# A change to a kernel

A Trainium2 kernel in raw Bass. Each change is traced through the code before it is run; then its result is given, and at the end why.

## The inputs

From the reference program:

~~~python
D_MODEL = 1024
BATCH = 1
SEQ = 512
DEPTH = 1
HEAD_DIM = 64
A_HEADS = 8
A_KV = 2
A_GROUP = A_HEADS // A_KV
A_WINDOW = 128
B_HEADS = 8
B_KV = 2
B_GROUP = B_HEADS // B_KV
CMP_LEN = 32
CMP_STRIDE = 16
CMP_HIDDEN = 256
SLC_LEN = 64
SLC_TOPK = 16
B_WINDOW = 512
Q_BLOCK = 128
REL_BUCKETS = 32
REL_MAX_EXACT = 16
REL_MAX_DIST = 128
PEER_HEADS = 8
PEER_KEYS = 128
PEER_EXPERTS = PEER_KEYS * PEER_KEYS
PEER_QDIM = 256
PEER_HALF = PEER_QDIM // 2
PEER_TOPK = 16
PEER_CHUNK = 128
PLE_DIM = 256
EPS = 1e-6
A_QW = A_HEADS * HEAD_DIM
A_KVW = A_KV * HEAD_DIM
B_QW = B_HEADS * HEAD_DIM
B_KVW = B_KV * HEAD_DIM
IN_SPLIT_SIZES = (A_QW, A_KVW, A_KVW, B_QW, B_KVW, B_KVW, B_KVW, B_KVW, B_KVW, B_KVW, 3 * B_HEADS, 2 * D_MODEL)
IN_COLS = sum(IN_SPLIT_SIZES)
kernel_name = "hybrid_swa_nsa_peer_block"
_drawn_inputs = setup_inputs
def setup_inputs(seed: int = 0) -> dict:
    key = jax.random.key(seed)
    ks = jax.random.split(key, 32)
    f32 = jnp.float32
    def nrm(k, shape, scale):
        return jax.random.normal(k, shape, f32) * scale
    L, D = DEPTH, D_MODEL
    return {
        'x': nrm(ks[0], (BATCH, SEQ, D), 1.0),
        'p': nrm(ks[1], (DEPTH, BATCH, SEQ, PLE_DIM), 1.0),
        'g_mix': 1.0 + nrm(ks[2], (L, D), 0.05),
        'w_in': nrm(ks[3], (L, D, IN_COLS), D ** -0.5),
        'a_sink': nrm(ks[4], (L, A_KV, A_GROUP), 0.5),
        'rel_bias': nrm(ks[5], (REL_BUCKETS, A_HEADS + B_HEADS), 0.5),
        'cmp_pos': nrm(ks[6], (L, CMP_LEN, HEAD_DIM), 0.1),
        'cmp_k_w1': nrm(ks[7], (L, CMP_LEN * HEAD_DIM, CMP_HIDDEN), (CMP_LEN * HEAD_DIM) ** -0.5),
        'cmp_k_w2': nrm(ks[8], (L, CMP_HIDDEN, HEAD_DIM), CMP_HIDDEN ** -0.5),
        'cmp_v_w1': nrm(ks[9], (L, CMP_LEN * HEAD_DIM, CMP_HIDDEN), (CMP_LEN * HEAD_DIM) ** -0.5),
        'cmp_v_w2': nrm(ks[10], (L, CMP_HIDDEN, HEAD_DIM), CMP_HIDDEN ** -0.5),
        'w_up_a': nrm(ks[11], (L, A_QW, D), A_QW ** -0.5),
        'w_up_b': nrm(ks[12], (L, B_QW, D), B_QW ** -0.5),
        'w_o': nrm(ks[13], (L, D, D), D ** -0.5),
        'g_ffn': 1.0 + nrm(ks[14], (L, D), 0.05),
        'peer_wq': nrm(ks[15], (L, D, PEER_HEADS * PEER_QDIM), D ** -0.5),
        'peer_k1': nrm(ks[16], (L, PEER_KEYS, PEER_HALF), PEER_HALF ** -0.5),
        'peer_k2': nrm(ks[17], (L, PEER_KEYS, PEER_HALF), PEER_HALF ** -0.5),
        'peer_u': nrm(ks[18], (L, PEER_EXPERTS, D), D ** -0.5),
        'peer_v': nrm(ks[19], (L, PEER_EXPERTS, D), 0.5),
        'g_ple': 1.0 + nrm(ks[20], (L, D), 0.05),
        'w_ple_gate': nrm(ks[21], (L, D, D), D ** -0.5),
        'w_ple': nrm(ks[22], (L, PLE_DIM, D), PLE_DIM ** -0.5),
        'g_final': 1.0 + nrm(ks[23], (D,), 0.05),
    }
def setup_inputs(seed=0):
    import zlib
    import numpy as np
    out = dict(_drawn_inputs(seed))
    spreads = {}
    factors = {'a_sink': 6.374, 'g_ple': 6.548}
    for name, (base, spread) in spreads.items():
        noise = np.random.default_rng([zlib.crc32(name.encode()), seed]).standard_normal(out[name].shape)
        drawn = base * np.exp(spread * noise) if base else spread * noise
        out[name] = __import__('jax').numpy.asarray(drawn.astype(out[name].dtype))
    for name, factor in factors.items():
        out[name] = (out[name] * factor).astype(out[name].dtype)
    return out
~~~

## The kernel

This version passes the check below. Parts that the changes do not touch are left out, as marked.

~~~python
import math
from contextlib import ExitStack
import numpy as np
import concourse.bass as bass
from concourse import mybir
D = 1024
S = 512
P = 128
TILES = S // P
KC = D // P
HALF = 512
DH = 64
# ... lines 13 to 16 left out
CMP_LEN, CMP_STRIDE, CMP_HID = 32, 16, 256
NCMP = S // CMP_STRIDE - CMP_LEN // CMP_STRIDE + 1
LPAIR = CMP_LEN // 2
PK = 128
PH = 8
TK = 16
COLS = PH * TK
PLE = 256
EPS = 1e-6
NEG = -1e30
# ... lines 27 to 53 left out
SLOTS = 8
NG = 2
DT = (TILES - NG) * P
CHUNKS = PK
SRING = 4
WGRP = 4
# ... lines 60 to 67 stand in the diff
DOT_OF_STEP = [-(-TOP_SPAN * s // TOP_UNITS) + 2 for s in range(TOP_UNITS)]
CHAINS = 6
LATE = 4
HT = 2 * P
# ... lines 72 to 85 left out
def build(nc, a, out):
    f32, i32, u32 = mybir.dt.float32, mybir.dt.int32, mybir.dt.uint32
    ALU, ACT, AX = mybir.AluOpType, mybir.ActivationFunctionType, mybir.AxisListType
    V, T, A, G = nc.vector, nc.tensor, nc.scalar, nc.gpsimd
    ctx = ExitStack()
    with ctx:
        def sb(name, shape, dt=f32):
            return ctx.enter_context(nc.sbuf_tensor(name, shape, dt))
        def sem(name):
            return ctx.enter_context(nc.semaphore(name))
        ident = sb("ident", [P, P])
        iota = sb("iota", [P, P])
        small = sb("small", [P, 8 + 8 + CMP_LEN + 8 + 256 + 256])
        gmix, gple = small[:, 0:8], small[:, 8:16]
        posT = small[:, 16:48]
# ... lines 101 to 106 stand in the diff
        dots = sb("dots", [P, NG, COLS])
        wts = sb("wts", [P, NG, COLS])
# ... lines 109 to 111 left out
        late_gelu = sb("late_gelu", [P, LATE, DT])
        ARENA = 50176
        ar = sb("arena", [P, ARENA])
        def place(start, shape, dt=None):
            n = int(np.prod(shape))
            assert start + n <= ARENA, (start, shape)
# ... lines 118 to 122 left out
            if len(shape) == 3:
                v = v.rearrange("p (a b c) -> p a b c", a=shape[0], b=shape[1])
            return v, start + n
        XS, ODD, SRG = 40960, 45056, 46080
# ... lines 127 to 133 left out
        early, _ = place(SL, [TILES, D])
        slots = [place(SL + i * D, [D])[0] for i in range(SLOTS - 2)] + [xs[:, t, :] for t in range(NG, TILES)]
# ... lines 136 to 143 stand in the diff
        at = 0
        hT, at = place(at, [KC, S])
# ... lines 146 to 167 left out
        mixed, _ = place(0, [CHUNKS, DT])
# ... lines 169 to 195 left out
        h2T1, h2e = place(H2, [KC, HT])
# ... lines 197 to 200 left out
        esel, ra = place(ra, [PH, TK])
        gdif, ra = place(ra, [TILES, COLS])
        gsum, ra = place(ra, [PH])
        grec, ra = place(ra, [PH])
        first, ra = place(ra, [2, COLS])
        second, ra = place(ra, [2, COLS])
        gateD, ra = place(ra, [2, COLS])
        assert ra == 120 * DT
        pickT, _ = place(ODD, [4, DT])
# ... lines 210 to 215 stand in the diff
        gfin, ta = place(ta, [D])
        tT, ta = place(ta, [2, KC, P])
        tsig, ta = place(ta, [2, D])
        tjunk, ta = place(ta, [D])
        assert ta <= 68 * DT
        hot, hot_end = place(cme, [S + P])
        assert hot_end <= SL
        hot = hot[0:BUCKETS + 1, :]
        psum = ctx.enter_context(nc.psum_tensor("psum", [P, 8, HALF], f32))
# ... lines 225 to 237 stand in the diff
        consts_loaded = sem("consts_loaded")
        rel_loaded = sem("rel_loaded")
# ... lines 240 to 288 left out
        matches_found = sem("matches_found")
        matches_numbered = sem("matches_numbered")
# ... lines 291 to 296 stand in the diff
        rows_back = sem("rows_back")
        stream_loaded = [sem(f"stream_loaded{i}") for i in range(SRING)]
        split_ready = sem("split_ready")
        dense_gates_ready = sem("dense_gates_ready")
        picks_turned = sem("picks_turned")
        picks_out = sem("picks_out")
        dense_scores = sem("dense_scores")
        dense_gelu = sem("dense_gelu")
        hot1_ready = sem("hot1_ready")
        hot2_apart = sem("hot2_apart")
        hot2_gated = sem("hot2_gated")
        mix_made = sem("mix_made")
        mix_applied = sem("mix_applied")
        mix_copied = sem("mix_copied")
# ... lines 311 to 330 left out
        SWA, SLC, WIN, CMP = range(4)
# ... lines 332 to 398 left out
        def _(sp):
            for t in range(TILES):
                sp.dma_start(xs[:, t, :], a["x"][t * P:(t + 1) * P, :]).then_inc(x_loaded[t], 16)
            sp.dma_start(small[:, :], a["small"]).then_inc(consts_loaded, 16)
            sp.dma_start(relb[0:BUCKETS, :], a["rel_bias"]).then_inc(rel_loaded, 16)
            sp.dma_start(hot[:, :], a["hot"]).then_inc(rel_loaded, 16)
            for b in range(NBLK):
# ... lines 406 to 420 left out
                if b == B_WQ0 + RING:
                    sp.wait_ge(wo_added, 2 * NG)
                    for t in range(NG):
                        sp.dma_start(xdram[t, :, :], xs[:, t, :]).then_inc(rows_stashed, 16)
                if b == B_WQ1 + RING - 1:
                    sp.wait_ge(wo_added, 2 * TILES)
                    for t in range(NG, TILES):
                        sp.dma_start(xdram[t, :, :], xs[:, t, :]).then_inc(rows_stashed, 16)
            for i in range(2 * CHUNKS):
# ... lines 430 to 435 left out
                if i == CHUNKS + SRING - 1:
                    sp.wait_ge(mix_made, WG)
                    for t in range(NG):
                        sp.dma_start(xs[:, t, :], xdram[t, :, :]).then_inc(rows_back, 16)
                if i == CHUNKS + FIRST_TAIL:
                    sp.wait_ge(row_used, low_slots)
# ... lines 442 to 464 left out
        def _(pool):
            G.memset(epsc[:, :], EPS).then_inc(pool_consts_set, 1)
            G.iota(iota[:, :], pattern=[[1, P]], base=0, channel_multiplier=0,
                   allow_small_or_imprecise_dtypes=True).then_inc(pool_consts_set, 1)
            G.memset(ident[:, :], 0.0).then_inc(pool_consts_set, 1)
            G.memset(cmask, 0.0).then_inc(pool_consts_set, 1)
            pool.wait_ge(pool_consts_set, 4)
            G.affine_select(out=ident[:, :], in_=ident[:, :], compare_op=ALU.not_equal, fill=1.0, base=0,
                            pattern=[[-1, P]], channel_multiplier=1).then_inc(pool_consts_set, 1)
            G.affine_select(out=cmask, in_=cmask, compare_op=ALU.is_ge, fill=NEG, base=-(CMP_LEN - 1),
                            pattern=[[P, TILES], [-CMP_STRIDE, NCMP]], channel_multiplier=1).then_inc(pool_consts_set, 1)
            for i, (n, rh, br) in enumerate(BATCH):
                w = NCMP if br == CMP else P * len(key_tiles(n, br))
                pool.wait_ge(scale_ready, i + 1)
                for r in range(REP):
# ... lines 480 to 487 stand in the diff
                    pool.wait_ge(experts_known, 1)
                if n == 4 * 8:
                    pool.wait_ge(experts_known, 2)
                if n == COLS // 2:
                    pool.wait_ge(experts_known, 3)
                if n == COLS:
                    pool.wait_ge(experts_known, 4)
# ... lines 495 to 507 stand in the diff
                    pool.wait_ge(experts_known, 3)
                if t == 2:
# ... lines 510 to 513 left out
                G.tensor_copy(idxf, idxu[t % 2]).then_inc(numbers_step, 1)
                pool.wait_ge(numbers_step, steps + 1)
                i4 = idxf.rearrange("p (h s) k -> p h s k", s=2)
                G.tensor_scalar(i4[:, :, 0, :], i4[:, :, 0, :], float(PK), None, ALU.mult).then_inc(numbers_step, 1)
                pool.wait_ge(numbers_step, steps + 2)
                off = 0
                for a0, na, b0, b1 in LOW_RUNS + HIGH_RUNS:
                    nb = b1 - b0
                    d = cidx[:, :, off:off + na * nb].rearrange("p h (x y) -> p h x y", x=na)
                    last = G.tensor_tensor(d, i4[:, :, 0, a0:a0 + na].unsqueeze(3).broadcast_to([P, PH, na, nb]),
                                           i4[:, :, 1, b0:b1].unsqueeze(2).broadcast_to([P, PH, na, nb]), ALU.add)
                    off += na * nb
                last.then_inc(numbers_made, 1)
            def number_matches(t, c):
                h0, h1, k0, n = chain(c)
                eq = matches(t, c)
                pool.wait_ge(numbers_made, t)
                pool.wait_ge(matches_found, CHAINS * (t - 1) + c + 1)
# ... lines 532 to 545 stand in the diff
                        apply_late(FIRST_MIX + step - 1)
                        if step == WG:
                            for c in range(FIRST_MIX + WG, CHUNKS):
                                apply_late(c)
                for t in range(1, TILES):
                    step = FIRST_STEP[t]
                    after_low, after_high = [DOT_OF_STEP[step + x] + SLOTS for x in (2, 3)]
                    if n == (SLOTS - 1 if t == 1 else DOT_OF_STEP[step - 1] + SLOTS):
# ... lines 554 to 559 left out
        def _(act):
            nac = [0]
            def after(ins):
                nac[0] += 1
                ins.then_inc(act_step, 1)
                act.wait_ge(act_step, nac[0])
# ... lines 566 to 568 left out
            def first_root(t):
                A.activation(stat[:, 4 + t:5 + t], stat[:, t:t + 1], ACT.Sqrt, scale=1.0 / D,
                             bias=epsc[:, :]).then_inc(rms_ready, 1)
# ... lines 572 to 582 left out
            for k in range(KC):
                act.wait_ge(rows_turned, k + 1)
                A.activation(hT[:, k, :], ps[k][:, :], ACT.Copy, scale=gmix[:, k:k + 1]).then_inc(hT_ready, 1)
            for j in range(11):
                act.wait_ge(proj_ready, j + 1)
                q = j < 4 or 5 <= j < 9
                A.activation(qk[:, j, :], ps[j % 8], ACT.Copy, scale=SCALE if q else 1.0).then_inc(proj_out, 1)
            for t in range(TILES):
                act.wait_ge(proj_ready, ZT + t + 1)
                A.activation(vn[:, t, :], ps[(ZT + t) % 8][:, 0:NAT_COLS], ACT.Copy).then_inc(proj_out, 1)
# ... lines 593 to 601 left out
            def pt_evac(i):
                n, rh, br = BATCH[i]
                rowsn = NCMP if br == CMP else P
                for q in range(PAIRS[i], PAIRS[i + 1]):
                    if q % 2 == 0:
# ... lines 607 to 609 left out
                        A.activation(pts[0:rowsn, q % 4, :], ps[5 + q % 2][0:rowsn, :], ACT.Copy).then_inc(turned_out_act, 1)
            for i in range(len(BATCH) + 2):
                if i >= 2:
                    pt_evac(i - 2)
                if i < len(BATCH):
# ... lines 615 to 619 left out
                    for r in range(REP):
                        last = A.activation(sw[:, i % 3, r, 0:w], sw[:, i % 3, r, 0:w], ACT.Exp,
                                            bias=nm[:, i, r:r + 1], accum_out=den[:, i, r:r + 1])
                    last.then_inc(exp_ready, 1)
                    if i % 2:
                        m, j = divmod(i // 2, 2)
                        act.wait_ge(gate_made, i // 2 + 1)
                        A.activation(gz[:, :, m, j * HT:(j + 1) * HT], ps[4].rearrange("p (h n) -> p h n", h=2),
                                     ACT.Copy).then_inc(gate_out, 1)
            act.wait_ge(gate_out, 2 * KC)
            for h in range(2):
                for m in range(0, KC, 2):
                    A.activation(gz[:, h, m:m + 2, :], gz[:, h, m:m + 2, :], ACT.Sigmoid).then_inc(gate_sig, 1)
            def peer_norm(t0, t1):
                for t in range(t0, t1):
                    act.wait_ge(wo_added, 2 * t + 2)
                    norm_rows(t, 8, hn)
                    A.activation(stat[:, 12 + t:13 + t], stat[:, 8 + t:9 + t], ACT.Sqrt, scale=1.0 / D,
                                 bias=epsc[:, :]).then_inc(rms_ready, 1)
            def turned_evac(h2T, h):
                for b in range(4):
                    act.wait_ge(rows_turned, KC + 4 * h + b + 1)
                    A.activation(h2T[:, 2 * b:2 * b + 2, :], ps[4 * h + b].rearrange("p (a b) -> p a b", a=2),
                                 ACT.Copy).then_inc(hT_ready, 1)
            def query_evac(h, p):
                act.wait_ge(query_ready, PH * h + p + 1)
                A.activation(qT[:, 2 * p:2 * p + 2, :], ps[4 + p % 2].rearrange("p (a b) -> p a b", a=2),
                             ACT.Copy).then_inc(query_out, 1)
            def score_evac(h, p):
                act.wait_ge(keyscores_ready, PH * h + p + 1)
                for t in range(2):
                    A.activation(s12[2 * h + t][:, 2 * p:2 * p + 2, :],
                                 ps[6 + p % 2][:, t * 2 * PK:(t + 1) * 2 * PK].rearrange("p (a b) -> p a b", a=2),
                                 ACT.Copy).then_inc(keyscores_out, 1)
# ... lines 654 to 659 left out
            def gate_exp(t):
                act.wait_ge(gate_args_ready, t + 1)
                A.activation(gdif[:, t, :], gdif[:, t, :], ACT.Exp).then_inc(gate_exps_ready, 1)
            def tail_norm(o):
                t = ORDER[o]
                act.wait_ge(sum_out, o + 1)
                A.activation(tjunk, xs[:, t, :], ACT.Square, accum_out=stat[:, 16 + t:17 + t]).then_inc(tail_rms, 1)
                act.wait_ge(tail_rms, 2 * o + 1)
                A.activation(stat[:, 32 + t:33 + t], stat[:, 16 + t:17 + t], ACT.Sqrt, scale=1.0 / D, bias=epsc[:, :]).then_inc(tail_rms, 1)
            def tail_gate(o):
                t = ORDER[o]
                act.wait_ge(tail_rrms, o + 1)
                for c in range(2):
                    act.wait_ge(tail_gate_made, 2 * o + c + 1)
                    A.activation(tsig[:, o % 2, c * HALF:(c + 1) * HALF], ps[TURN_BANK[o] + c], ACT.Sigmoid,
                                 scale=stat[:, 36 + t:37 + t]).then_inc(tail_gate_ready, 1)
            def tail_last_norm(o):
                t = ORDER[o]
                act.wait_ge(tail_added, o + 1)
                A.activation(tjunk, xs[:, t, :], ACT.Square, accum_out=stat[:, 20 + t:21 + t]).then_inc(final_rms, 1)
                act.wait_ge(final_rms, 2 * o + 1)
                A.activation(stat[:, 40 + t:41 + t], stat[:, 20 + t:21 + t], ACT.Sqrt, scale=1.0 / D, bias=epsc[:, :]).then_inc(final_rms, 1)
            def tail_last_in_halves():
# ... lines 683 to 685 left out
                for c in range(2):
                    half = slice(c * HALF, (c + 1) * HALF)
                    act.wait_ge(tail_gate_made, 2 * o + c + 1)
                    A.activation(tsig[:, o % 2, half], ps[TURN_BANK[o] + c], ACT.Sigmoid,
                                 scale=stat[:, 36 + t:37 + t]).then_inc(tail_gate_ready, 1)
# ... lines 691 to 693 left out
                    A.activation(tjunk[:, half], xs[:, t, half], ACT.Square,
                                 accum_out=stat[:, 48 + c:49 + c]).then_inc(final_rms, 1)
                    act.wait_ge(final_rms, 2 * o + 2 * c + 1)
                    if c == 0:
                        A.activation(stat[:, 50:51], stat[:, 48:49], ACT.Identity, scale=1.0 / D,
                                     bias=epsc[:, :]).then_inc(final_rms, 1)
                    else:
                        A.activation(stat[:, 40 + t:41 + t], stat[:, 49:50], ACT.Sqrt, scale=1.0 / D,
                                     bias=stat[:, 50:51]).then_inc(final_rms, 1)
# ... lines 703 to 706 left out
            for t in range(NG):
                act.wait_ge(rows_normed, TILES + NG)
                A.activation(dot_rows[t], hn[t], ACT.Copy).then_inc(dot_rows_ready, 1)
            turned_evac(h2T1, 1)
            heads_evac(1)
# ... lines 712 to 729 stand in the diff
                act.wait_ge(mix_made, g + 1)
                A.activation(mixed[:, c0:CHUNKS, WGRP * g:WGRP * (g + 1)],
                             mix_bank(g).rearrange("p (j c) -> p c j", j=WGRP)[:, c0:CHUNKS, :],
                             ACT.Copy).then_inc(mix_copied, 1)
            def part_hots(g):
                if g >= 2:
                    act.wait_ge(mix_made, g - 1)
                for j in range(WGRP):
                    tok = WGRP * g + j
                    last = A.activation(hot2[:, g % 2, j, :], iota[:, :], ACT.Abs, scale=-1.0,
                                        bias=pickT[:, 1, tok:tok + 1])
                last.then_inc(hot2_apart, 1)
            def gate_hots(g):
# ... lines 743 to 756 stand in the diff
                    act.wait_ge(picks_out, 3)
                g = c - FIRST_MIX
                if 1 <= g <= WG:
                    copy_mix(g - 1)
                if 0 <= g + 1 < WG:
                    if g == -1:
# ... lines 763 to 770 stand in the diff
                    gate_exp(3)
                if c == FIRST_MIX + 8:
# ... lines 773 to 787 left out
        def _(dve):
            ndv = [0]
            def after(ins):
                ndv[0] += 1
                ins.then_inc(dve_step, 1)
                dve.wait_ge(dve_step, ndv[0])
            V.memset(relb[BUCKETS:BUCKETS + 1, :], NEG).then_inc(mask_row_set, 1)
            def first_square(t):
                dve.wait_ge(x_loaded[t], 16)
                V.tensor_tensor_reduce(out=early[:, t, :], in0=xs[:, t, :], in1=xs[:, t, :], scale=1.0, scalar=0.0,
                                       op0=ALU.mult, op1=ALU.add, accum_out=stat[:, t:t + 1]).then_inc(squares_ready, 1)
            def first_norm(t):
                dve.wait_ge(rms_ready, t + 1)
                after(V.reciprocal(stat[:, 24 + t:25 + t], stat[:, 4 + t:5 + t]))
                V.tensor_scalar(early[:, t, :], xs[:, t, :], stat[:, 24 + t:25 + t], None, ALU.mult).then_inc(rows_normed, 1)
# ... lines 803 to 819 left out
            for kv in range(2):
                j = 11 + kv
                dve.wait_ge(proj_ready, j + 1)
                for g in range(GROUPS):
                    src = ps[j % 8][g * DH:(g + 1) * DH, :]
                    for par in range(2):
# ... lines 826 to 828 left out
                        V.tensor_tensor(cm[par * DH:(par + 1) * DH, kv, :, g * NCMP:(g + 1) * NCMP], v, pos,
                                        ALU.add).then_inc(windows_ready, 1)
# ... lines 831 to 840 left out
            def scores(i):
# ... lines 842 to 844 left out
                if br == CMP:
# ... lines 846 to 849 left out
                    V.tensor_tensor(dst, src, mask, ALU.add).then_inc(scores_biased, 4)
# ... lines 851 to 855 left out
                for j in range(4):
# ... lines 857 to 859 left out
                    bias = (biasA if br == SWA else biasB)[:, h, w - 1::-1]
                    dve.wait_ge(scores_ready, 4 * i + j + 1)
                    V.tensor_tensor_reduce(out=sw[:, i % 3, u, 0:w], in0=ps[j][:, 0:w], in1=bias,
                                           scale=1.0, scalar=sink[:, h:h + 1] if br == SWA else NEG,
# ... lines 864 to 866 left out
                if br == SWA:
                    after(ins)
                    ins = V.tensor_tensor(by_group(esk[:, i, :]), heads_of(sink, rh), by_group(nm[:, i, :]), ALU.add)
# ... lines 870 to 999 left out
            def number_experts(t, h0, h1, k0, n):
                nh = h1 - h0
                eq = scratch(t)[:, 0:nh * 8 * n].rearrange("p (h k c) -> p h k c", h=nh, k=8)
                shape = [P, nh, 8, n]
# ... lines 1004 to 1007 left out
            def find_matches(t, c):
                h0, h1, k0, n = chain(c)
                shape = [P, h1 - h0, 8, n]
# ... lines 1011 to 1047 left out
            def tail_turned(o):
                for c in range(2):
                    dve.wait_ge(tail_turned_pe, 2 * o + c + 1)
                    V.tensor_tensor(tT[:, o % 2, 4 * c:4 * c + 4, :], ps[TURN_BANK[o] + c].rearrange("p (a b) -> p a b", a=4),
                                    gple[:, 4 * c:4 * c + 4].unsqueeze(2).broadcast_to([P, 4, P]), ALU.mult).then_inc(tail_lhs_ready, 1)
            def tail_add(o):
# ... lines 1054 to 1060 left out
                V.tensor_tensor(xs[:, t, :], xs[:, t, :], tsig[:, o % 2, :], ALU.add).then_inc(tail_added, 1)
            def tail_out(o):
# ... lines 1063 to 1065 left out
                V.scalar_tensor_tensor(xs[:, t, :], xs[:, t, :], stat[:, 44 + t:45 + t], gfin,
                                       ALU.mult, ALU.mult).then_inc(tile_done, 1)
            def add_in_halves():
# ... lines 1069 to 1071 left out
                for c in range(2):
# ... lines 1073 to 1075 left out
                    V.tensor_tensor(xs[:, t, half], xs[:, t, half], tsig[:, o % 2, half], ALU.add).then_inc(tail_added, 1)
            def out_in_halves():
# ... lines 1078 to 1081 left out
                for c in range(2):
                    half = slice(c * HALF, (c + 1) * HALF)
                    V.scalar_tensor_tensor(xs[:, t, half], xs[:, t, half], stat[:, 44 + t:45 + t], gfin[:, half],
                                           ALU.mult, ALU.mult).then_inc(tile_done, 1)
            def add_dense(t):
# ... lines 1087 to 1089 left out
                else:
                    dve.wait_ge(values_made, CHUNKS)
# ... lines 1092 to 1111 left out
            add_mixer(3)
            peer_norm(2, 4)
# ... lines 1114 to 1120 stand in the diff
                                       scale=1.0, scalar=0.0, op0=ALU.mult, op1=ALU.add,
                                       accum_out=dots[:, t, col:col + 1]).then_inc(row_used, 1)
            def weigh(t):
                dve.wait_ge(gelu_ready, t + 1)
                V.tensor_tensor(wts[:, t, :], dots[:, t, :], gate[:, t * COLS:(t + 1) * COLS],
                                ALU.mult).then_inc(weights_ready, 1)
# ... lines 1127 to 1133 stand in the diff
                if k == 0:
                    V.tensor_scalar(early_sum, row_slot(n), w, None, ALU.mult).then_inc(row_used, 1)
# ... lines 1136 to 1142 stand in the diff
                dve.wait_ge(row_gathered[n % SLOTS], 16 * (n // SLOTS + 1))
                if k == k0 + 1:
                    V.tensor_scalar(odd, row, w, None, ALU.mult).then_inc(row_used, 1)
                    return
                to = odd if (k - k0) % 2 else xs[:, t, :] if t else early_sum
# ... lines 1148 to 1154 stand in the diff
                V.tensor_tensor(xs[:, t, :], xs[:, t, :], odd, ALU.add).then_inc(sum_out, 1)
            def apply_mix(g):
                c0 = first_copied(g)
                dve.wait_ge(mix_copied, g + 1)
                dve.wait_ge(dense_gelu, c0)
                at = mixed[:, 0:c0, WGRP * g:WGRP * (g + 1)]
                V.tensor_tensor(at, at, mix_bank(g).rearrange("p (j c) -> p c j", j=WGRP)[:, 0:c0, :],
                                ALU.mult).then_inc(mix_applied, 1)
            def later_top(t, step):
# ... lines 1164 to 1174 left out
                if step == 4:
                    for c in range(3, CHAINS):
                        sum_matches(t, c)
                    if t < NG:
                        publish(t, 0, PH, 0, TK)
                    else:
                        split(t)
# ... lines 1182 to 1187 stand in the diff
            dve.wait_ge(dot_rows_ready, NG)
            dve.wait_ge(rows_turned, KC + 8)
            for k in range(EARLY_DOTS):
                dot(*divmod(k, COLS))
                step, off = divmod((k - 2) * TOP_UNITS, TOP_SPAN)
# ... lines 1193 to 1203 left out
                    gates(0)
                    gates(1)
# ... lines 1206 to 1231 stand in the diff
            weigh(1)
            dve.wait_ge(sum_out, 1)
            for k in range(COLS):
# ... lines 1235 to 1238 left out
                    tail_turned(0)
                if k == 84:
# ... lines 1241 to 1255 stand in the diff
                if k == 122:
                    tail_out(1)
# ... lines 1258 to 1265 left out
        def _(pe):
# ... lines 1267 to 1530 left out
            def turn_picks():
                pe.wait_ge(split_ready, 2)
                pe.wait_ge(dense_gates_ready, 2)
                for t in range(2):
                    T.transpose(ps[4][:, t * P:(t + 1) * P], first[:, t, :], ident[:, :])
                for t in range(2):
                    last = T.transpose(ps[4][:, DT + t * P:DT + (t + 1) * P], second[:, t, :], ident[:, :])
                last.then_inc(picks_turned, 1)
# ... lines 1539 to 1551 stand in the diff
                last.then_inc(mix_made, 1)
            for c in range(CHUNKS):
                if c == TURN_AT:
                    turn_picks()
                u = next_block(c)
                if c < 2:
                    pe.wait_ge(keyscores_out, 4 * PH - 2 + 2 * c)
# ... lines 1559 to 1572 stand in the diff
                    last = T.matmul(ps[VALUE_BANK[t] + h], mixed[:, c, t * P:(t + 1) * P],
                                    stream[:, c % SRING, h * HALF:(h + 1) * HALF],
                                    start=(c == 0), stop=(c == CHUNKS - 1))
                return last
            for c in range(CHUNKS - SRING):
# ... lines 1578 to 1582 left out
                next_block(CHUNKS + c)
                values(c, 0)
                values(c, 1).then_inc(values_made, 1)
# ... lines 1586 to 1589 left out
            for c in range(CHUNKS - SRING, CHUNKS):
                values(c, 1).then_inc(values_made, 1)
# ... lines 1592 to 1601 left out
def lay_out(i):
# ... lines 1603 to 1631 left out
    small = np.concatenate([
# ... lines 1633 to 1666 left out
~~~

## The check

Each version is built for the chip and then run in the instruction-level simulator with its race detector on. The run must end, and the outputs must be finite and agree with the reference within bounds. A version can fail by a data race, a semaphore race, a deadlock, NaN or inf, wrong values, a read of memory that it has not written, or a refusal by the build. The simulator fills memory that was never written with NaN and refuses most reads of bytes that still belong to an earlier tile.

## Change 1, to the kernel above

~~~diff
--- before.py
+++ after.py
@@ -60,8 +60,15 @@
 WG = DT // WGRP
 FIRST_MIX = 62
 TURN_AT = 60
-EARLY_DOTS = 134
-STEP_ROWS = (2, 2, 3)
+EARLY_DOTS = 136
+STEP_ROWS = (2, 2, 2, 2, 3)
+MID = 16
+MID_PARTS = P // MID
+MID_AT = 176
+MID_GELU = FIRST_MIX + 30
+MID_BACK = FIRST_MIX + 36
+DN = DT - MID
+MID_FIRST = DN // WGRP
 TOP_UNITS = 23
 TOP_SPAN = 119
 FIRST_STEP = {1: 0, 2: 13, 3: 18}
@@ -101,6 +108,13 @@
         sink = small[:, 48:56]
         w2 = small[:, 56:312].rearrange("p (v h d) -> p v h d", v=2, h=2)
         pkeys = small[:, 312:568].rearrange("p (h n) -> p h n", h=2)
+        mid_pick = small[:, 312:568].rearrange("p (a k) -> p a k", a=2)
+        mid_wide = small[:, 56:184]
+        mid_sel = small[:, 184:184 + 2 * MID].rearrange("p (a c) -> p a c", a=2)
+        mid_idx = small[:, 216:216 + MID].bitcast(i32)
+        mid_dots = small[:, 232:232 + MID]
+        mid_same_token = small[:, 248:248 + MID]
+        mid_same_part = small[:, 264:264 + MID_PARTS]
         eidx = sb("eidx", [P, NG * COLS], i32)
         gate = sb("gate", [P, NG * COLS])
         stat = sb("stat", [P, 64])
@@ -136,8 +150,11 @@
         assert SL + (SLOTS - 2) * D <= XS
         def rows_taken(step):
             return EARLY_DOTS + sum(STEP_ROWS[s % len(STEP_ROWS)] for s in range(step))
-        early_sums = rows_taken(WG + 1) - NG * COLS
-        low_slots = NG * COLS + -(-early_sums // SLOTS) * SLOTS
+        u_rows = NG * COLS + MID
+        early_sums = rows_taken(WG + 1) - u_rows
+        low_slots = u_rows + -(-early_sums // SLOTS) * SLOTS
+        def u_row(i):
+            return i if i < MID_AT else i + MID
         vslots = slots[:SLOTS - 2] + [place(H2 + i * D, [D])[0] for i in range(2)]
         def row_slot(n):
             return (slots if n < low_slots else vslots)[n % SLOTS]
@@ -210,6 +227,8 @@
         hot1, ha = place(XS, [2, WGRP, P])
         hot2, ha = place(ha, [2, WGRP, P])
         assert ha == XS + NG * D
+        h_wide = (hot1[:, 1, :, :], hot2[:, 1, :, :])
+        token_wide = hot2[:, 0, 0, :]
         wpg, ta = place(0, [KC, D])
         wple, ta = place(ta, [2, D])
         pT, ta = place(ta, [2, S])
@@ -225,13 +244,15 @@
         ps = [psum[:, i, :] for i in range(8)]
         dot_rows = [psum[:, 2 * t:2 * t + 2, :].rearrange("p a b -> p (a b)") for t in range(NG)]
         def chunk_scores(c):
-            return ps[6 + c % 2][:, 0:DT]
+            return ps[6 + c % 2][:, 0:DN]
         def mix_bank(g):
             return ps[4 + g % 2]
         def groups_before(c):
             return min(max(c - FIRST_MIX, 0), WG)
         def first_copied(g):
-            return FIRST_MIX + g + 1
+            return FIRST_MIX + g + 1 if g < MID_FIRST else 0
+        def late_groups(c):
+            return min(groups_before(c), MID_FIRST)
         rdram = nc.dram_tensor("bias_rows", (2 * HEADS, S + P), f32, kind="Internal").ap()
         xdram = nc.dram_tensor("late_rows", (TILES, P, D), f32, kind="Internal").ap()
         x_loaded = [sem(f"x_loaded{t}") for t in range(TILES)]
@@ -291,6 +312,13 @@
         gate_args_ready = sem("gate_args_ready")
         gate_exps_ready = sem("gate_exps_ready")
         experts_known = sem("experts_known")
+        mid_wide_ready = sem("mid_wide_ready")
+        mid_spread = sem("mid_spread")
+        mid_known = sem("mid_known")
+        mid_rows_made = sem("mid_rows_made")
+        mid_gelu = sem("mid_gelu")
+        mid_weighed = sem("mid_weighed")
+        mid_weights_out = sem("mid_weights_out")
         row_gathered = [sem(f"row_gathered{b}") for b in range(SLOTS)]
         row_used = sem("row_used")
         rows_stashed = sem("rows_stashed")
@@ -480,8 +508,22 @@
                     last = G.tensor_scalar(sw[:, i % 3, r, 0:w], sw[:, i % 3, r, 0:w],
                                            scl[:, i, r:r + 1], None, ALU.mult)
                 last.then_inc(probs_ready, 1)
+            def fetch(n, table, picks):
+                if n >= SLOTS:
+                    pool.wait_ge(row_used, n - SLOTS + 1)
+                if low_slots <= n < low_slots + SLOTS and n % SLOTS >= SLOTS - 2:
+                    pool.wait_ge(dense_scores, CHUNKS)
+                G.indirect_dma_start(out=row_slot(n), out_offset=None, in_=table,
+                                     in_offset=bass.IndirectOffsetOnAxis(ap=picks, axis=0)
+                                     ).then_inc(row_gathered[n % SLOTS], 16)
             def gather(n):
-                values, k = divmod(n, NG * COLS)
+                if MID_AT <= n < MID_AT + MID:
+                    c = n - MID_AT
+                    if c == 0:
+                        pool.wait_ge(mid_known, 1)
+                    fetch(n, a["u"], mid_idx[:, c:c + 1])
+                    return
+                values, k = divmod(n - MID if n >= MID_AT else n, NG * COLS)
                 col = k // COLS * COLS + PICK_ORDER[k % COLS]
                 if n == 0:
                     pool.wait_ge(merged, 2 * KC)
@@ -495,13 +537,7 @@
                 if n == SLOTS - 2:
                     pool.wait_ge(rows_stashed, 16 * TILES)
                     pool.wait_ge(rows_normed, 2 * TILES)
-                if n >= SLOTS:
-                    pool.wait_ge(row_used, n - SLOTS + 1)
-                if low_slots <= n < low_slots + SLOTS and n % SLOTS >= SLOTS - 2:
-                    pool.wait_ge(dense_scores, CHUNKS)
-                G.indirect_dma_start(out=row_slot(n), out_offset=None, in_=a["v"] if values else a["u"],
-                                     in_offset=bass.IndirectOffsetOnAxis(ap=eidx[:, col:col + 1], axis=0)
-                                     ).then_inc(row_gathered[n % SLOTS], 16)
+                fetch(n, a["v"] if values else a["u"], eidx[:, col:col + 1])
             def number_pairs(t):
                 steps = 2 * (t - 1)
                 if t == 1:
@@ -532,14 +568,14 @@
                 G.tensor_tensor(eq, eq, cidx[:, h0:h1, 0:n].unsqueeze(2).broadcast_to([P, h1 - h0, 8, n]),
                                 ALU.mult).then_inc(matches_numbered, 1)
             def apply_late(c):
-                late = WGRP * groups_before(c)
+                late = WGRP * late_groups(c)
                 if late == 0:
                     return
                 pool.wait_ge(dense_gelu, c + 1)
-                pool.wait_ge(mix_copied, groups_before(c))
+                pool.wait_ge(mix_copied, late_groups(c))
                 G.tensor_tensor(mixed[:, c, 0:late], mixed[:, c, 0:late], late_gelu[:, c % LATE, 0:late],
                                 ALU.mult).then_inc(late_applied, 1)
-            for n in range(2 * NG * COLS):
+            for n in range(2 * NG * COLS + MID):
                 gather(n)
                 for step in range(1, WG + 1):
                     if n == rows_taken(step) + SLOTS - 1:
@@ -712,18 +748,18 @@
             gate_exp(0)
             gate_exp(1)
             def gelu_dots(t):
-                act.wait_ge(row_used, COLS * (t + 1))
+                act.wait_ge(row_used, u_row(COLS * (t + 1) - 1) + 1)
                 A.activation(dots[:, t, :], dots[:, t, :], ACT.Gelu_apprx_tanh).then_inc(gelu_ready, 1)
             def dense_activate(c):
-                late = WGRP * groups_before(c)
+                late = WGRP * late_groups(c)
                 sc = chunk_scores(c)
                 act.wait_ge(dense_scores, c + 1)
                 if late:
                     if c - LATE > FIRST_MIX:
                         act.wait_ge(late_applied, c - LATE - FIRST_MIX)
                     last = A.activation(late_gelu[:, c % LATE, 0:late], sc[:, 0:late], ACT.Gelu_apprx_tanh)
-                if late < DT:
-                    last = A.activation(mixed[:, c, late:DT], sc[:, late:DT], ACT.Gelu_apprx_tanh)
+                if late < DN:
+                    last = A.activation(mixed[:, c, late:DN], sc[:, late:DN], ACT.Gelu_apprx_tanh)
                 last.then_inc(dense_gelu, 1)
             def copy_mix(g):
                 c0 = first_copied(g)
@@ -743,14 +779,28 @@
                 act.wait_ge(hot2_apart, g + 1)
                 for j in range(WGRP):
                     tok = WGRP * g + j
-                    last = A.activation(hot2[:, g % 2, j, :], hot2[:, g % 2, j, :], ACT.Relu,
-                                        scale=pickT[:, 3, tok:tok + 1], bias=pickT[:, 2, tok:tok + 1])
+                    if g < MID_FIRST:
+                        last = A.activation(hot2[:, g % 2, j, :], hot2[:, g % 2, j, :], ACT.Relu,
+                                            scale=pickT[:, 3, tok:tok + 1], bias=pickT[:, 2, tok:tok + 1])
+                    else:
+                        last = A.activation(hot2[:, g % 2, j, :], hot2[:, g % 2, j, :], ACT.Relu, scale=-1.0, bias=1.0)
                 last.then_inc(hot2_gated, 1)
+            def widen():
+                act.wait_ge(rows_stashed, 16 * TILES)
+                A.activation(token_wide.rearrange("p (q c) -> p q c", c=MID),
+                             ident[:, P - MID:P].unsqueeze(1).broadcast_to([P, MID_PARTS, MID]), ACT.Copy).then_inc(mid_wide_ready, 1)
+                for k in range(KC):
+                    last = A.activation(h_wide[k // 4][:, k % 4, :].rearrange("p (q c) -> p q c", c=MID),
+                                        h2T1[:, k, DN:DT].unsqueeze(1).broadcast_to([P, MID_PARTS, MID]), ACT.Copy)
+                    if k % 4 == 3:
+                        last.then_inc(mid_wide_ready, 1)
             for c in range(CHUNKS):
+                if c == 48:
+                    widen()
                 if c == 8:
                     act.wait_ge(experts_known, 3)
                 if c == TURN_AT:
-                    act.wait_ge(picks_turned, 2)
+                    act.wait_ge(picks_turned, 3)
                     A.activation(pickT[:, 0:2, :], ps[4].rearrange("p (a b) -> p a b", a=2), ACT.Copy).then_inc(picks_out, 1)
                     A.activation(pickT[:, 2, :], ps[5][:, 0:DT], ACT.Copy).then_inc(picks_out, 1)
                     A.activation(pickT[:, 3, :], ps[5][:, 0:DT], ACT.Copy, scale=-1.0).then_inc(picks_out, 1)
@@ -763,8 +813,15 @@
                         act.wait_ge(rows_stashed, 16 * TILES)
                     part_hots(g + 1)
                 dense_activate(c)
+                if c == TURN_AT + 1:
+                    act.wait_ge(mid_rows_made, 1)
+                if c == MID_BACK:
+                    A.activation(pickT[:, 2, DN:DT], ps[6 + c % 2][:, DT:DT + MID], ACT.Copy).then_inc(mid_weights_out, 1)
                 if 0 <= g + 1 < WG:
                     gate_hots(g + 1)
+                if c == MID_GELU:
+                    act.wait_ge(row_used, MID_AT + MID)
+                    A.activation(mid_dots, mid_dots, ACT.Gelu_apprx_tanh).then_inc(mid_gelu, 1)
                 if c == 40:
                     gate_exp(2)
                 if c == 54:
@@ -1114,7 +1171,7 @@
             number_high(0, 3)
             publish(0, 0, 8, 8, 16)
             def dot(t, k):
-                n = t * COLS + k
+                n = u_row(t * COLS + k)
                 col = PICK_ORDER[k]
                 dve.wait_ge(row_gathered[n % SLOTS], 16 * (n // SLOTS + 1))
                 V.tensor_tensor_reduce(out=row_slot(n), in0=dot_rows[t], in1=row_slot(n),
@@ -1127,7 +1184,7 @@
                 dve.wait_ge(weights_ready, t + 1)
             early_sum = psum[:, 0:2, :].rearrange("p a b -> p (a b)")
             def sum_early(k):
-                n = NG * COLS + k
+                n = u_rows + k
                 w = wts[:, 0, PICK_ORDER[k]:PICK_ORDER[k] + 1]
                 dve.wait_ge(row_gathered[n % SLOTS], 16 * (n // SLOTS + 1))
                 dve.wait_ge(row_used, n)
@@ -1136,7 +1193,7 @@
                     return
                 V.scalar_tensor_tensor(early_sum, row_slot(n), w, early_sum, ALU.mult, ALU.add).then_inc(row_used, 1)
             def accumulate(t, k):
-                n = (NG + t) * COLS + k
+                n = u_rows + t * COLS + k
                 w = wts[:, t, PICK_ORDER[k]:PICK_ORDER[k] + 1]
                 k0 = 0 if t else early_sums
                 row = row_slot(n)
@@ -1148,7 +1205,7 @@
                 dve.wait_ge(row_used, n if k == k0 else n - 1)
                 V.scalar_tensor_tensor(to, row, w, to, ALU.mult, ALU.add).then_inc(row_used, 1)
             def close(t):
-                dve.wait_ge(row_used, (NG + t + 1) * COLS)
+                dve.wait_ge(row_used, u_rows + (t + 1) * COLS)
                 if t == 0:
                     dve.wait_ge(rows_back, 16 * NG)
                     after(V.tensor_tensor(xs[:, t, :], xs[:, t, :], early_sum, ALU.add))
@@ -1182,6 +1239,14 @@
             def make_hots(g):
                 if g >= 2:
                     dve.wait_ge(mix_made, g - 1)
+                if g >= MID_FIRST:
+                    dve.wait_ge(mid_weights_out, 1)
+                    for j in range(WGRP):
+                        tok = WGRP * g + j
+                        last = V.tensor_scalar(hot1[:, g % 2, j, :], iota[:, :], pickT[:, 0, tok:tok + 1],
+                                               pickT[:, 2, tok:tok + 1], ALU.is_equal, ALU.mult)
+                    last.then_inc(hot1_ready, 1)
+                    return
                 V.tensor_tensor(hot1[:, g % 2, :, :], iota[:, :].unsqueeze(1).broadcast_to([P, WGRP, P]),
                                 pickT[:, 0, WGRP * g:WGRP * (g + 1)].unsqueeze(2).broadcast_to([P, WGRP, P]),
                                 ALU.is_equal).then_inc(hot1_ready, 1)
@@ -1206,26 +1271,58 @@
                 if k == EARLY_DOTS - 13:
                     gates(2)
                     gates(3)
+            def spread_picks():
+                apart = [P, 2, MID_PARTS, MID]
+                V.tensor_reduce(mid_same_part, ident[:, :].rearrange("p (q c) -> p q c", c=MID), AX.X, ALU.add)
+                after(V.tensor_reduce(mid_same_token, ident[:, :].rearrange("p (q c) -> p c q", c=MID), AX.X, ALU.add))
+                V.tensor_tensor(mid_pick.rearrange("p a (q c) -> p a q c", c=MID),
+                                ps[5][:, DT:2 * DT].rearrange("p (a q c) -> p a q c", a=2, c=MID),
+                                mid_same_part.unsqueeze(1).unsqueeze(3).broadcast_to(apart), ALU.mult).then_inc(mid_spread, 1)
+                dve.wait_ge(mid_spread, 1)
+                after(V.tensor_reduce(mid_sel, mid_pick.rearrange("p a (q c) -> p a c q", c=MID), AX.X, ALU.add))
+                V.tensor_copy(mid_idx, mid_sel[:, 0, :]).then_inc(mid_known, 1)
+            def mid_dot(c):
+                n = MID_AT + c
+                if c == 0:
+                    dve.wait_ge(mid_rows_made, 1)
+                dve.wait_ge(row_gathered[n % SLOTS], 16 * (n // SLOTS + 1))
+                V.tensor_tensor_reduce(out=row_slot(n), in0=dot_rows[0], in1=row_slot(n), scale=1.0, scalar=0.0,
+                                       op0=ALU.mult, op1=ALU.add, accum_out=mid_dots[:, c:c + 1]).then_inc(row_used, 1)
+            def weigh_mid():
+                dve.wait_ge(mid_gelu, 1)
+                after(V.tensor_tensor(mid_dots, mid_dots, mid_sel[:, 1, :], ALU.mult))
+                shape = [P, MID_PARTS, MID]
+                V.tensor_tensor(mid_wide.rearrange("p (q c) -> p q c", c=MID), mid_dots.unsqueeze(1).broadcast_to(shape),
+                                mid_same_part.unsqueeze(2).broadcast_to(shape), ALU.mult).then_inc(mid_weighed, 1)
             def take_row(n):
-                if n < NG * COLS:
-                    dot(*divmod(n, COLS))
+                if MID_AT <= n < MID_AT + MID:
+                    mid_dot(n - MID_AT)
                     return
-                if n == NG * COLS:
+                if n < u_rows:
+                    dot(*divmod(n - MID if n >= MID_AT else n, COLS))
+                    return
+                if n == u_rows:
                     weigh(0)
-                sum_early(n - NG * COLS)
+                sum_early(n - u_rows)
             dve.wait_ge(picks_out, 3)
             dve.wait_ge(rows_stashed, 16 * TILES)
             make_hots(0)
+            spread_picks()
             taken = EARLY_DOTS
             for s in range(WG + 1):
-                if s + 1 < WG:
+                if 1 <= s < WG - 1:
                     make_hots(s + 1)
-                if s >= 1:
+                if 1 <= s <= MID_FIRST:
                     apply_mix(s - 1)
+                if s == MID_GELU - FIRST_MIX + 3:
+                    weigh_mid()
                 more = STEP_ROWS[s % len(STEP_ROWS)]
                 for n in range(taken, taken + more):
                     take_row(n)
                 taken += more
+                if s == 0:
+                    dve.wait_ge(mid_rows_made, 1)
+                    make_hots(1)
             for k in range(early_sums, COLS):
                 accumulate(0, k)
             close(0)
@@ -1241,15 +1338,15 @@
                     tail_add(0)
                 if k == 90:
                     tail_out(0)
-                if k == 102:
+                if k == 92:
                     add_dense(2)
-                if k == 103:
+                if k == 93:
                     add_dense(3)
                     tail_scale(1)
-                if k == 105:
+                if k == 95:
                     tail_turned(1)
                     tail_scale(2)
-                if k == 106:
+                if k == 96:
                     tail_turned(2)
                 if k == 119:
                     tail_add(1)
@@ -1539,13 +1636,26 @@
                 for t in range(2):
                     last = T.transpose(ps[5][:, t * P:(t + 1) * P], gateD[:, t, :], ident[:, :])
                 last.then_inc(picks_turned, 1)
+                pe.wait_ge(mid_wide_ready, 3)
+                T.matmul(ps[5][:, DT:DT + P], token_wide, esel.rearrange("p h k -> p (h k)"), start=True, stop=True)
+                T.matmul(ps[5][:, DT + P:DT + 2 * P], token_wide, gateD[:, 1, :], start=True,
+                         stop=True).then_inc(picks_turned, 1)
+            def mid_rows():
+                pe.wait_ge(row_used, COLS)
+                for k in range(KC):
+                    last = T.matmul(ps[k // 4][:, (k % 4) * P:(k % 4 + 1) * P],
+                                    h_wide[k // 4][:, k % 4, :], ident[:, :], start=True, stop=True)
+                last.then_inc(mid_rows_made, 1)
             def mix(g):
                 pe.wait_ge(hot1_ready, g + 1)
                 pe.wait_ge(hot2_gated, g + 1)
                 if g < 2:
                     pe.wait_ge(picks_out, 3)
+                    pe.wait_ge(mid_spread, 1)
+                elif g - 2 < MID_FIRST:
+                    pe.wait_ge(mix_applied, g - 1)
                 else:
-                    pe.wait_ge(mix_applied, g - 1)
+                    pe.wait_ge(mix_copied, g - 1)
                 for j in range(WGRP):
                     last = T.matmul(mix_bank(g)[:, j * P:(j + 1) * P], hot1[:, g % 2, j, :], hot2[:, g % 2, j, :],
                                     start=True, stop=True)
@@ -1559,14 +1669,20 @@
                 else:
                     pe.wait_ge(dense_gelu, c - 1)
                 for k in range(KC):
-                    last = T.matmul(chunk_scores(c), u[:, k * P:(k + 1) * P], h2T1[:, k, :], start=(k == 0), stop=(k == KC - 1))
+                    last = T.matmul(chunk_scores(c), u[:, k * P:(k + 1) * P], h2T1[:, k, 0:DN], start=(k == 0), stop=(k == KC - 1))
+                if c == MID_BACK:
+                    pe.wait_ge(mid_weighed, 1)
+                    last = T.matmul(ps[6 + c % 2][:, DT:DT + MID], mid_wide, mid_same_token, start=True, stop=True)
                 last.then_inc(dense_scores, 1)
+                if c == TURN_AT + 1:
+                    mid_rows()
                 if c == 0:
                     scores(1, PH - 1)
                 if 0 <= c - FIRST_MIX < WG:
                     mix(c - FIRST_MIX)
             pe.wait_ge(dense_gelu, CHUNKS)
-            pe.wait_ge(mix_applied, WG)
+            pe.wait_ge(mix_applied, MID_FIRST)
+            pe.wait_ge(mix_copied, WG)
             pe.wait_ge(late_applied, CHUNKS - 1 - FIRST_MIX)
             def values(c, t):
                 for h in range(2):
~~~

### Trace

**Step 1. Hunks in order.**
- Constants: `EARLY_DOTS` 136, `STEP_ROWS` (2,2,2,2,3), `MID`=16, `DN`=240, `MID_FIRST`=60, `MID_GELU`=92, `MID_BACK`=98.
- `mid_*` views alias `small` columns 56–567 (`w2`, `pkeys`).
- `u_rows`, `low_slots` and `u_row` renumber the gathered rows.
- `h_wide` and `token_wide` alias `hot1`/`hot2`.
- `chunk_scores` narrows to 240; `first_copied` is 0 for g≥60; `late_groups` is added.
- Seven semaphores are added.
- Pool: `fetch`, 16 rows at n=176..191, `apply_late` bounds, loop to 528.
- ACT: `gelu_dots`, `dense_activate`, `gate_hots`, `widen`, extra waits, `pickT` rewrite at c=98.
- DVE: renumbering, `make_hots` for mid groups, `spread_picks`, `mid_dot`, `weigh_mid`, step loop, tail positions.
- PE: two more matmuls in bank 5, `mid_rows` in banks 0/1, `mix` waits, a small matmul in the chunk bank at c=98, end waits.

**Step 2. Row numbering.** Five steps take 11 rows. `rows_taken(64)` = 136+132+8 = 276 and `rows_taken(65)` = 279. `u_rows` = 272, so `early_sums` = 7 and `low_slots` = 280. The loop takes rows 136..278; `accumulate(0, 7)` starts at n=279. `gather(192)` uses 192−16=176 and `gather(272)` uses 256, the first value row. `u_row(127)`+1 = 128 and `u_row(255)`+1 = 272. Producer and consumer agree.

**Step 3. Aliases in `small`.** Do `mid_sel` (184–215), `mid_idx` (216–231), `mid_dots` (232–247), `mid_same_token` (248–263) and `mid_same_part` (264–271) overlap? They do not. `mid_pick` covers `pkeys`, whose last PE use is `scores(1, PH - 1)` at c=0. DVE writes after `picks_out` 3, which follows `picks_turned` at PE's c=60. The PSUM page's in-order matmul completion closes that.

**Step 4. `widen`.** It writes `hot1[1]`, `hot2[1]` and `hot2[0,0]`, inside xs tiles 0 and 1. ACT waits `rows_stashed`, 16*TILES, and earlier waited `rows_normed`, TILES + NG. Slots use tiles 2 and 3 only. Increments of `mid_wide_ready` are 1 (token), k=3 and k=7, a total of 3, matching PE's wait. ACT at c=48 needs nothing from PE's c=60.

Who overwrites them? `part_hots(0)` overwrites `token_wide` at c=61, after ACT waited `picks_turned` 3. `make_hots(1)` and `part_hots(1)` overwrite `h_wide`: DVE waits `mid_rows_made` before the first, and ACT waits it at c=61, before c=62. `make_hots(0)` writes `hot1[0]` only.

**Step 5. Bank 5.** PE writes columns 256–511 before `picks_turned` 3; ACT reads after 3, DVE reads after `picks_out` 3. `mix(1)` rewrites bank 5 after `pe.wait_ge(mid_spread, 1)`. No two engines meet there. Each matmul is a closed group, so clearing bits loses nothing.

**Step 6. Algebra.** `token_wide` gives partition q·16+c the picks of token 240+c, that is tile 3 partition 112+c. `esel` belongs to the last tile split, and `split_ready` 2 precedes the read; it sits above 114·DT, untouched by dense chunks below 60. Multiplying by `mid_same_part` and reducing over q leaves pick q·16+column. `mid_rows` puts that token's features on the same partition. `mid_wide` with `mid_same_token` sums to out[pick, token]. The rewritten `pickT[:, 2, DN:DT]` is therefore gelu(dot)·gate. `hot1` carries it and `hot2` becomes relu(1−d), an exact one-hot. The left-out `split` decides whether `esel` still holds the plain expert number; the name and the gathers suggest it.

**Step 7. Banks 0/1.** `mid_rows` waits `row_used`, COLS, so the 128 tile-0 dots are done; later dots read banks 2/3. `mid_dot` reads after `mid_rows_made`. `early_sum` first writes at n=272, behind row 191 on DVE and its `row_used` wait.

**Step 8. Deadlock around c=61.** PE needs 128 rows; DVE takes 136 before `picks_out`. Pool reaches its first late point at n=138+7=145, so those rows arrive freely. `apply_late(63)` at n=147 needs `mix_copied` 1, from ACT c=63. `mix(1)` needs `hot1_ready` 2, after rows 136 and 137. Gather 176 needs `mid_known`, already set by `spread_picks`. No cycle.

**Step 9. Middle trip.** `rows_taken(25)`=191 and `rows_taken(26)`=193, so row 191 is taken at s=25. ACT at c=92 waits 192, while s=25 needs only `mix_copied` 25 (c=87). `weigh_mid` at s=33 needs mixes through 32 (PE c=94) and ACT's c=95 copy. PE waits `mid_weighed` at c=98; its `mix(35)` at c=97 already needs s=34. It ends.

**Step 10. Bank 6 at c=98.** ACT copies columns 256–271 after `dense_activate(98)` has raised `dense_gelu` to 99. PE's c=100 scores rewrite bank 6 waiting only `dense_gelu` 99. Can they collide? `gate_hots(37)` follows the copy in ACT's FIFO and raises `hot2_gated` to 38; PE's `mix(37)` at c=99 waits for 38 before c=100. The collision is excluded. PE's `last` at c=98 is the small matmul, so ACT reads finished data.

**Step 11. Mid groups.** `make_hots(60)` at s=59 waits `mid_weights_out`. `apply_mix` runs 0..59, giving `mix_applied` 60. `mix(61)` waits `mix_applied` 60; `mix(62)` and `mix(63)` wait `mix_copied` 61 and 62. `copy_mix(60..63)` writes columns 240–255 of all chunks; dense stops at 240 and Pool at 240. `late_applied` is raised for c=63..127, 65 times, as PE waits. Values wait `mix_copied` 64.

**Step 12. Operands.** `bias=1.0` on Relu is an immediate, which the Trainium skill's ScalarE page allows. `tensor_scalar` takes two fp32 [P,1] pointers. `spread_picks` has one PSUM input and three free dims. `mid_idx` is a converted int32 copy. `mid_sel` and `mid_dots` are separated by `after`; the two first reductions share one FIFO.

**Step 13. Tail and unseen lines.** Moving `add_dense(2)` to k=92 keeps it after `tail_out(0)` at 90; the visible SP wait is `row_used` 280, met far earlier. The position of `gelu_dots(1)`, now waiting 272 (s=61), is left out, as are some tail waits. `weigh(1)` is after the loop, so a call after ACT's loop is compatible.

**Step 14. Weighing.** No fault follows from the printed lines. The riskiest access is the bank-6 copy at c=98, closed by `hot2_gated` through `pe.wait_ge(hot2_gated, g + 1)`. Remaining doubt lies in `split` and the placement of `gelu_dots(1)`. The forecast is that the version will pass.

Verdict before the run: it passes the check (chance of passing: 80 in 100).

### Result

The version failed with a data race.

~~~text
RaceCondition: Single-core race (core 0)
WRITE(arena) without proper synchronization with prior op READ(arena) which is Activation instruction #1064, but this WRITE is only synchronized with Activation instructions through #1058.
Prior Instruction I-5067 : ACT Activation wait:S[mix_made]>=62 out=[dt.float32@arena_set+42496:[[50176, 128], [1, 128]]] in=[dt.float32@iota_set:[[128, 128], [1, 128]], dt.float32@arena_set+45564:[[50176, 128], [1, 1]], -1, 0] func=ActivationFunctionType.Abs 
Current Instruction I-7665 : DVE TensorScalarPtr wait:S[row_gathered0]>=576 out=[dt.float32@arena_set+45056:[[50176, 128], [1, 1024]]] in=[dt.float32@arena_set+34816:[[50176, 128], [1, 1024]], dt.float32@wts_set+16:[[256, 128], [1, 1]]] op0=AluOpType.mult reverse0=False op1=AluOpType.bypass reverse1=False apply_transpose=False is_tensor_scalar_addr=False is_scalar_tensor_tensor=False is_tensor_tensor_scan=False negate_second_output=False  update:S[row_used]++1
~~~

## Trying a fix

The writer is DVE's `odd` product: `row_gathered0` at 576 is 16·36, so n=280, k=8, which is `k0 + 1` with `early_sums` 7. It fills `arena` from 45056, where `pickT` also starts. The reader is ACT's `part_hots(63)`: 45564 is 45056+256+252, thus `pickT[:, 1, 252]`, and its wait is `mix_made` 62. Before the change `apply_mix(63)` made DVE wait `mix_copied` 64, raised after every read of `pickT` on ACT. The line `if 1 <= s <= MID_FIRST:` ends those calls at `apply_mix(59)`, hence at `mix_copied` 60; taking rows 276 to 278 adds no order with group 63. A repair can restore DVE's wait for the last copy before `odd` is reused. After the step loop, one wait on `mix_copied` covers that, with the later reuses too. The SP reload already waits `mix_made` WG, so it needs nothing.

~~~diff
--- before.py
+++ after.py
@@ -1324,4 +1324,5 @@
                     dve.wait_ge(mid_rows_made, 1)
                     make_hots(1)
+            dve.wait_ge(mix_copied, WG)
             for k in range(early_sums, COLS):
                 accumulate(0, k)
~~~

ACT raises `mix_copied` to 64 in `copy_mix(63)` at c=126, after `part_hots(63)` at c=124, so DVE's write of `odd` follows all reads of `pickT`. 64 is the final count, so no later increment can race. By then DVE has made `hot1` for group 63 and taken 279 rows, which feeds Pool past its last late step at n=283, so no cycle shows. The left-out `split` and tail, or wrong values, could still hide a second fault. Chance of passing: 77 in 100.

The patched version passed the check.

The run confirms that the final `mix_copied` wait closes the race and that no second fault lay behind it in this check; the patched version was not run on a chip. The patch cures the fault and keeps the change whole. It orders slightly more than the fault needs: `accumulate(0, 7)`, which writes `early_sum`, now waits too. The printed code would also allow a wait for `hot2_gated` at `WG`, which comes earlier on ACT; no run tested that.

## Why change 1 failed

The rule comes from the message and from the Trainium skill's overview: engines synchronize only through semaphores, so where a buffer is placed over another that a different engine still reads, the first write to any of the shared bytes must be ordered after that engine's last read of those bytes, by a direct wait or through a chain of waits. Before the change `apply_mix` ran for every group, and its last wait on `mix_copied` also guarded `odd`. On a chip a late ACT could read weighted row values in place of the numbers that `part_hots` compares with `iota`. That was not run.

The trace in hindsight. Step 11 counted right but missed the fault. It noted that "`apply_mix` runs 0..59, giving `mix_applied` 60" and followed only PE's waits on `mix_applied` and `mix_copied`. It did not ask what else the removed `dve.wait_ge(mix_copied, g + 1)` for groups 60..63 had ordered.

Step 2 placed `accumulate(0, 7)` at n = 279 but never asked where the next row, k = 8, writes. The printed `XS, ODD, SRG = 40960, 45056, 46080` leaves 1024 columns at `ODD`, and `pickT, _ = place(ODD, [4, DT])` takes all of them, so the name `odd` was the hint to follow. The line that places `odd` is left out; the message gives its address.

Step 14 then chose the bank-6 copy as the riskiest access. Its sentence "No fault follows from the printed lines" is false, because the unguarded reuse at `ODD` was there to suspect. The numbers 276 and 279 of step 2, the 65 of step 11 and the c=98 ordering of step 10 hold. The doubts about `split` and `gelu_dots(1)` did not come true: the patched version passed with both as they were.

To carry over. When a change drops the last trips of a call that contains a wait, list every later read, write and semaphore increment on that engine that the wait also ordered, including writes to regions that reuse another buffer's address, and check that another wait still orders each one that needs it.
